# A change to a kernel

A Trainium2 kernel in Tile for eight cores. Each change is traced through the code before it is run; then its result is given, and at the end why.

## The inputs

From the reference program:

~~~python
D_MODEL = 1024
BATCH = 1
SEQ = 256
DEPTH = 2
N_MEM = 256
N_MIXERS = 2
N_CONV_LAYERS = (DEPTH + 1) // 2
N_NSA_LAYERS = DEPTH // 2
CONV_WIDTH = 3
NSA_HEADS = 16
NSA_HEAD_DIM = D_MODEL // NSA_HEADS
NSA_KV_GROUPS = 4
NSA_HPG = NSA_HEADS // NSA_KV_GROUPS
CMP_BLOCK = 32
CMP_STRIDE = 16
CMP_HIDDEN = 2 * NSA_HEAD_DIM
SEL_BLOCK = 64
SEL_TOPK = 16
SEL_FORCE = 1.0e4
WINDOW = 512
Q_BLOCK = 128
XATTN_HEADS = 4
XATTN_HEAD_DIM = 128
XATTN_WIDTH = XATTN_HEADS * XATTN_HEAD_DIM
MIX_WIDTH = D_MODEL + XATTN_WIDTH
CONV_IN_WIDTH = 3 * D_MODEL + XATTN_WIDTH
NSA_IN_WIDTH = (NSA_HEADS * NSA_HEAD_DIM + 6 * NSA_KV_GROUPS * NSA_HEAD_DIM
                + 3 * NSA_HEADS + XATTN_WIDTH)
FFN_HIDDEN = ((8 * D_MODEL + 3 * 256 - 1) // (3 * 256)) * 256
REL_BUCKETS = 32
REL_MAX_DIST = 128
RMS_EPS = 1e-6
NEG = -1e30
kernel_name = "hybrid_shortconv_nsa_interleaved"
_drawn_inputs = setup_float32
def setup_float32(seed: int = 0) -> dict:
    key = jax.random.key(0)
    ks = jax.random.split(key, 24)
    nrm = lambda k, shape, fan_in: jax.random.normal(k, shape, jnp.float32) * (fan_in ** -0.5)
    gain = lambda k, shape: 1.0 + 0.1 * jax.random.normal(k, shape, jnp.float32)
    return {
        "x": jax.random.normal(ks[0], (BATCH, SEQ, D_MODEL), jnp.float32),
        "mem": jax.random.normal(ks[1], (BATCH, N_MEM, D_MODEL), jnp.float32),
        "norm_mix_g": gain(ks[2], (DEPTH, D_MODEL)),
        "norm_mem_g": gain(ks[3], (DEPTH, D_MODEL)),
        "norm_ffn_g": gain(ks[4], (DEPTH, D_MODEL)),
        "norm_final_g": gain(ks[5], (D_MODEL,)),
        "w_in_conv": nrm(ks[6], (N_CONV_LAYERS, D_MODEL, CONV_IN_WIDTH), D_MODEL),
        "conv_w": nrm(ks[7], (N_CONV_LAYERS, CONV_WIDTH, D_MODEL), CONV_WIDTH),
        "w_in_nsa": nrm(ks[8], (N_NSA_LAYERS, D_MODEL, NSA_IN_WIDTH), D_MODEL),
        "cmp_pos_k": 0.1 * jax.random.normal(ks[9], (N_NSA_LAYERS, CMP_BLOCK, NSA_HEAD_DIM), jnp.float32),
        "cmp_w1_k": nrm(ks[10], (N_NSA_LAYERS, CMP_BLOCK * NSA_HEAD_DIM, CMP_HIDDEN), CMP_BLOCK * NSA_HEAD_DIM),
        "cmp_w2_k": nrm(ks[11], (N_NSA_LAYERS, CMP_HIDDEN, NSA_HEAD_DIM), CMP_HIDDEN),
        "cmp_pos_v": 0.1 * jax.random.normal(ks[12], (N_NSA_LAYERS, CMP_BLOCK, NSA_HEAD_DIM), jnp.float32),
        "cmp_w1_v": nrm(ks[13], (N_NSA_LAYERS, CMP_BLOCK * NSA_HEAD_DIM, CMP_HIDDEN), CMP_BLOCK * NSA_HEAD_DIM),
        "cmp_w2_v": nrm(ks[14], (N_NSA_LAYERS, CMP_HIDDEN, NSA_HEAD_DIM), CMP_HIDDEN),
        "rel_bias": 0.5 * jax.random.normal(ks[15], (REL_BUCKETS, NSA_HEADS), jnp.float32),
        "w_mem_kv": nrm(ks[16], (DEPTH, D_MODEL, 2 * XATTN_WIDTH), D_MODEL),
        "w_out": nrm(ks[17], (DEPTH, MIX_WIDTH, D_MODEL), MIX_WIDTH),
        "w_ffn_in": nrm(ks[18], (DEPTH, D_MODEL, 2 * FFN_HIDDEN), D_MODEL),
        "w_ffn_out": nrm(ks[19], (DEPTH, FFN_HIDDEN, D_MODEL), FFN_HIDDEN),
    }
def setup_float32(seed=0):
    import zlib
    import numpy as np
    out = dict(_drawn_inputs(seed))
    spreads = {}
    factors = {'norm_mem_g': 5.544,
     'cmp_pos_k': 64.0,
     'cmp_pos_v': 3.762,
     'cmp_w1_k': 4.014,
     'cmp_w2_k': 3.787,
     'rel_bias': 2.959}
    for name, (base, spread) in spreads.items():
        noise = np.random.default_rng([zlib.crc32(name.encode()), seed]).standard_normal(out[name].shape)
        drawn = base * np.exp(spread * noise) if base else spread * noise
        out[name] = __import__('jax').numpy.asarray(drawn.astype(out[name].dtype))
    for name, factor in factors.items():
        out[name] = (out[name] * factor).astype(out[name].dtype)
    return out
def setup_inputs():
    return {k: jnp.asarray(v).astype(jnp.bfloat16) for k, v in setup_float32(0).items()}
~~~

## The kernel

This version passes the check below. Parts that the changes do not touch are left out, as marked.

~~~python
import math
import numpy as np
from concourse import mybir, bass
A = mybir.AluOpType
AF = mybir.ActivationFunctionType
bf = mybir.dt.bfloat16
f32 = mybir.dt.float32
NEG = -1e30
EPS = 1e-6
def input_shard_spec():
    return {}
def _onehots():
    n = np.arange(512)
    nf = np.maximum(n, 1).astype(np.float32)
    large = 16 + (np.log(nf / np.float32(16)) / np.float32(math.log(8)) * np.float32(16)).astype(np.int32)
    bucket = np.where(n < 16, n, np.minimum(large, 31))
    fwd = np.zeros((33, 512), np.float32)
    rev = np.zeros((33, 512), np.float32)
    for i in range(512):
        d = i - 256
        fwd[bucket[d] if d >= 0 else 32, i] = 1.0
        d = 255 - i
        rev[bucket[d] if d >= 0 else 32, i] = 1.0
    return np.concatenate([fwd, rev], axis=1)
class _InOrder:
    def __init__(self, tc, eng):
        self._tc, self._eng = tc, eng
    def __getattr__(self, name):
        f = getattr(self._eng, name)
        if not callable(f):
            return f
        def call(*a, **k):
            r = f(*a, **k)
            if hasattr(r, "ins"):
                self._tc.keep_in_program_order(r)
            return r
        return call
def kernel(tc, ins, outs):
    nc = tc.nc
    out = outs[0]
    G = [list(range(8))]
    import ml_dtypes
    oh_dram = nc.inline_tensor(_onehots().astype(ml_dtypes.bfloat16))
    ud = nc.dram_tensor("u_rep", [2, 128, 512], bf)
    with tc.sbuf_pool(name="sb", bufs=1) as P, tc.sbuf_pool(name="wk", bufs=2) as W2, \
            tc.psum_pool(name="ps", bufs=5) as PS, tc.psum_pool(name="pt", bufs=2) as PT, \
            tc.psum_pool(name="pw", bufs=1) as PW:
        sb = lambda shape, dt, name: P.tile(shape, dt, name=name)
        wk = lambda shape, dt, name: W2.tile(shape, dt, name=name)
        bank = lambda: PS.tile([128, 512], f32, name="p")
        tbank = lambda: PT.tile([128, 8, 128], bf, name="t")
        T, V, S, PL, SP = (_InOrder(tc, e) for e in (nc.tensor, nc.vector, nc.scalar, nc.gpsimd, nc.sync))
        mm = T.matmul
        ex = []
        for l in range(4):
# ... lines 56 to 63 left out
        with tc.collective(replica_groups=G, shared_outs=[t[:] for e in ex for t in e[:3]],
                           shared_ins=[t[:] for e in ex for t in e[3:]], sems=24) as cc:
            kp = lambda ap: ap.rearrange("(k p) c -> p k c", p=128)
            def load(name, ap, shape):
                t = sb(shape, bf, name)
                SP.dma_start(out=t[:], in_=ap)
                return t
            x_sb = sb([128, 2, 1024], bf, "x_sb")
            mem_sb = sb([128, 2, 1024], bf, "mem_sb")
# ... lines 73 to 75 left out
            ident = sb([128, 128], bf, "ident")
# ... lines 77 to 79 left out
            identf = sb([128, 128], f32, "identf")
# ... lines 81 to 92 left out
            S.activation(one_[:], one_[:], AF.Exp)
            grp = pid // 2
            mhalf = sb([128, 4], f32, "mhalf")
            PL.memset(mhalf[:], -0.5)
            PL.memset(mhalf[:, 3:4], -1.0)
            fsc = sb([128, 2], f32, "fsc")
            PL.memset(fsc[:, 0:1], 4.0)
            PL.memset(fsc[:, 1:2], 2.0)
            nsc = sb([128, 3], f32, "nsc")
            PL.memset(nsc[:, 0:1], 1.0)
            PL.memset(nsc[:, 1:2], 64.0)
            PL.memset(nsc[:, 2:3], 4.0)
            ones = sb([128, 1], bf, "ones")
            PL.memset(ones[:], 1.0)
            vp = sb([128, 258], f32, "vp")
            PL.memset(vp[:, 0:2], 0.0)
            S.dma_start(out=grows0[0:8, :], in_=ins["norm_mix_g"][0].rearrange("(k p) -> k p", p=128))
            S.dma_start(out=grows0[8:24, :], in_=ins["norm_mem_g"].rearrange("l (k p) -> (l k) p", p=128))
            def load_wkv(l):
                t = sb([128, 8, 192], bf, f"wkv{l}")
                wm = kp(ins["w_mem_kv"][l])
                SP.dma_start(out=t[:, :, 0:128], in_=wm[:, :, bass.ds(grp * 128, 128)])
                SP.dma_start(out=t[:, :, 128:192], in_=wm[:, :, bass.ds(pid * 64 + 512, 64)])
                return t
            def load_wo(l):
                wt_ = load(f"wot{l}", ins["w_out"][l, bass.ds(pid * 128, 128), :], [128, 1024])
                wm_ = load(f"wom{l}", ins["w_out"][l, bass.ds(pid * 64 + 1024, 64), :], [64, 1024])
                return wt_, wm_
            def load_wi(l, gu):
                wf = kp(ins["w_ffn_in"][l])
                SP.dma_start(out=wfi[l][:, :, gu * 352:gu * 352 + 352], in_=wf[:, :, bass.ds(pid * 352 + 2816 * gu, 352)])
            def load_wfo(l):
                SP.dma_start(out=wfo[l][:, 0:2, :], in_=ins["w_ffn_out"][l, bass.ds(pid * 352, 256), :].rearrange("(k p) c -> p k c", p=128))
                SP.dma_start(out=wfo[l][0:96, 2, :], in_=ins["w_ffn_out"][l, bass.ds(pid * 352 + 256, 96), :])
            wns = kp(ins["w_in_nsa"][0])
            def load_wn_kv(ids):
                for i in ids:
                    dst = {0: 128, 1: 192, 2: 256, 4: 320, 3: 512, 5: 576}[i]
                    SP.dma_start(out=wn[:, :, dst:dst + 64], in_=wns[:, :, bass.ds(grp * 64 + 1024 + i * 256, 64)])
            def load_w1(i):
                nm = "kv"[i]
                SP.dma_start(out=w1[:, i], in_=ins[f"cmp_w1_{nm}"][0].rearrange("(j p) c -> p j c", p=128))
                for a in range(2):
                    SP.dma_start(out=w2[:, i, a, :], in_=ins[f"cmp_w2_{nm}"][0])
            def after(*aps):
                SP.keepalive_nop([SP.lower_ap(ap) for ap in aps])
# ... lines 139 to 146 left out
            wq0 = load("wq0", wcv[:, :, bass.ds(grp * 128 + 3072, 128)], [128, 8, 128])
            wB = sb([128, 3, 8, 128], bf, "wB")
            for i in (0, 1, 2):
                SP.dma_start(out=wB[:, i], in_=wcv[:, :, bass.ds(pid * 128 + i * 1024, 128)])
            wo = [load_wo(0), None]
            xcol = load("xcol", ins["x"][0, :, bass.ds(pid * 128, 128)].rearrange("(k p) c -> p k c", p=128), [128, 2, 128])
            wfi = [sb([128, 8, 704], bf, f"wfi{l}") for l in range(2)]
            wfo = [sb([128, 3, 1024], bf, f"wfo{l}") for l in range(2)]
            wn = sb([128, 8, 646], bf, "wn")
            wgate = sb([128, 8, 48], bf, "wgate")
            w1 = sb([128, 2, 16, 128], bf, "w1")
            w2 = sb([128, 2, 2, 64], bf, "w2")
            load_wi(0, 0)
            load_wi(0, 1)
            load_wfo(0)
            SP.dma_start(out=grows2[0:16, :], in_=ins["cmp_pos_k"][0].rearrange("(j a) d -> j (a d)", a=2))
            SP.dma_start(out=grows2[16:32, :], in_=ins["cmp_pos_v"][0].rearrange("(j a) d -> j (a d)", a=2))
            wkv.append(None)
            def loads_ffn0():
                after(ex[1][5][:])
                load_wn_kv((0, 1, 2, 4))
                SP.dma_start(out=wn[:, :, 384:512], in_=wns[:, :, bass.ds(grp * 128 + 2608, 128)])
                load_wn_kv((3, 5))
                SP.dma_start(out=wgate[:], in_=wns[:, :, 2560:2608])
                load_w1(0)
            def loads_nsa():
                after(ex[3][5][:])
                load_w1(1)
                wkv[1] = load_wkv(1)
                wo[1] = load_wo(1)
                load_wi(1, 0)
                load_wi(1, 1)
                load_wfo(1)
            def sumsq(src, dst, use_act):
                junk = wk([128, 1024], bf, "junk")
                if use_act:
                    S.activation(junk[:], src, AF.Square, accum_out=dst)
                else:
                    V.tensor_tensor_reduce(out=junk[:], in0=src, in1=src, scale=1.0, scalar=0.0,
                                           op0=A.mult, op1=A.add, accum_out=dst)
            def rms2(ss, r):
                V.tensor_scalar(ss[:], ss[:], 1.0 / 1024, EPS, op0=A.mult, op1=A.add)
                PL.tensor_tensor(r[:], ss[:], mhalf[:, 0:2], op=A.pow)
            wp = PW.tile([128, 512], f32, name="wp")
            def warm(n):
                for _ in range(n):
                    mm(wp[:], lhsT=ident[:], rhs=mem_sb[:, 0, 0:512], start=True, stop=True)
            tg = tbank()
            T.transpose(tg[:, 0, 0:24], grows0[:], ident[0:24, 0:24])
            gT = sb([128, 32], f32, "gT")
            gT1 = sb([128, 8], f32, "gT1")
            V.tensor_copy(gT[:, 0:24], tg[:, 0, 0:24])
            posT = sb([128, 32], bf, "posT")
            def gains_late():
                tg = tbank()
                T.transpose(tg[:, 0, 0:32], grows[0:32, :], ident[0:32, 0:32])
                V.tensor_copy(gT1[:], tg[:, 0, 24:32])
            def pos_late():
                tg = tbank()
                T.transpose(tg[:, 0, 0:32], grows2[:], ident[0:32, 0:32])
                S.copy(posT[:], tg[:, 0, 0:32])
            BT = [sb([128, 256], bf, f"BT{h}") for h in range(2)]
# ... lines 209 to 215 left out
            rx = sb([128, 2], f32, "rx")
# ... lines 217 to 230 left out
            def x_T(hf):
                t = tbank()
                for k in range(8):
                    T.transpose(t[:, k, :], x_sb[:, hf, k * 128:(k + 1) * 128], ident[:])
                return t
            def x_scale(hf, t):
                V.tensor_tensor(hn0[:, :, hf * 128:(hf + 1) * 128], t[:], gT[:, 0:8].unsqueeze(2).to_broadcast([128, 8, 128]), op=A.mult)
            def fold_kv(l, act=0):
                for k in range(8):
                    g = gT[:, 8 + 8 * l + k:9 + 8 * l + k]
                    if k < 8 - act:
                        V.tensor_scalar(wkv[l][:, k, :], wkv[l][:, k, :], g, None, op0=A.mult)
                    else:
                        S.activation(wkv[l][:, k, :], wkv[l][:, k, :], AF.Copy, scale=g)
            def xattn_kv(l):
                kT = sb([128, 2, 256], bf, f"xkT{l}")
                vN = sb([128, 2, 64], bf, f"xvN{l}")
                kn = wk([128, 2, 2, 128], bf, "kn")
                for m in range(2):
                    p = bank()
                    for k in range(8):
                        mm(p[:, 0:192], lhsT=memT[:, k, m * 128:(m + 1) * 128],
                           rhs=wkv[l][:, k, :], start=k == 0, stop=k == 7)
                    S.activation(kn[:, 0, m, :], p[:, 0:128], AF.Copy, scale=rm[:, m:m + 1])
                    S.activation(vN[:, m, :], p[:, 128:192], AF.Copy, scale=rm[:, m:m + 1])
                    V.scalar_tensor_tensor(kn[:, 1, m, :], in0=p[:, 0:128], scalar=rm[:, m:m + 1],
                                           in1=kn[:, 0, m, :], op0=A.mult, op1=A.subtract)
                return kT, vN, kn
            def xattn_kT(kv):
                kT, vN, kn = kv
                t = tbank()
                for i in range(2):
                    for m in range(2):
                        T.transpose(t[:, i * 2 + m, :], kn[:, i, m, :], ident[:])
                V.tensor_copy(kT[:].rearrange("p a b -> p (a b)"), t[:, 0:4, :].rearrange("p a b -> p (a b)"))
            SC = 128 ** -0.5
            def xattn(qT, kv, dst, psc, nsc):
                kT, vN, _ = kv
                p = bank()
                mm(p[:, 0:256], lhsT=qT[0], rhs=kT[:, 0, :], start=True, stop=False)
                mm(p[:, 0:256], lhsT=qT[0], rhs=kT[:, 1, :], start=False, stop=False)
                mm(p[:, 0:256], lhsT=qT[1], rhs=kT[:, 0, :], start=False, stop=True)
                m = wk([128, 1], f32, "xm")
                V.reduce_max(m[:], p[:, 0:256], axis=mybir.AxisListType.X)
                V.tensor_scalar(m[:], m[:], nsc, None, op0=A.mult)
                yield
                pr = wk([128, 256], bf, "xp")
                sm = wk([128, 1], f32, "xsum")
                S.activation(pr[:], p[:, 0:256], AF.Exp, bias=m[:], scale=psc, accum_out=sm[:])
                V.reciprocal(sm[:], sm[:])
                V.tensor_scalar(pr[:], pr[:], sm[:], None, op0=A.mult)
                yield
                t = tbank()
                for i in range(2):
                    T.transpose(t[:, i, :], pr[:, i * 128:(i + 1) * 128], ident[:])
                pT = wk([128, 2, 128], bf, "xpT")
                S.copy(pT[:], t[:, 0:2, :])
                for i in range(2):
                    mm(p[0:64, 256:384], lhsT=vN[:, i, :], rhs=pT[:, i, :], start=i == 0, stop=i == 1)
                S.copy(dst, p[0:64, 256:384])
            sem_i = [0]
            def bcast(dst, src, **kw):
                sem = cc.sems[sem_i[0]]
                sem_i[0] += 1
                n = cc.remote_dma_broadcast_einops(dst[:], src[:], remote_sem=sem, **kw)
                cc.wait_inc(sem, n, acquire=[dst[:]])
            hres = sb([128, 256], f32, "hres")
            GC = (3, 5, 4, 6)
            def send(l, hf, p0, p1):
                snd = ex[l * 2 + hf][3]
                S.copy(snd[:, 0:4, :].rearrange("p a b -> p (a b)"), p0[:])
                V.tensor_copy(snd[:, 4:8, :].rearrange("p a b -> p (a b)"), p1[:])
                bcast(ex[l * 2 + hf][0], snd, rearrange="R p S f -> S p R f")
            def reduce(l, hf):
# ... lines 305 to 319 left out
                bcast(ssr, ssb, repeat="R p f -> S p R f")
            def rstat(l, hf, sc, ex_col, n):
                u = wk([128, 1], f32, "u")
                V.reduce_sum(u[:], ex[l * 2 + hf][2][:].rearrange("p a b -> p (a b)"), axis=mybir.AxisListType.X)
                r = wk([128, 3], f32, "r3")
                if sc is None:
                    PL.tensor_tensor(r[:, 0:1], u[:], mhalf[:, 0:1], op=A.pow)
                else:
                    u3 = wk([128, 3], f32, "u3")
                    V.tensor_scalar(u3[:, 0:n], sc, u[:], None, op0=A.mult)
                    PL.tensor_tensor(r[:, 0:n], u3[:, 0:n], mhalf[:, ex_col:ex_col + n], op=A.pow)
                return r
            def mix_out(l, hf, tok, mo, wo):
                ps = [bank(), bank()]
                for s_, w, first in ((mo, wo[1], True), (tok, wo[0], False)):
                    for j in range(8):
                        mm(ps[j // 4][:, (j % 4) * 128:(j % 4 + 1) * 128], lhsT=w[:, j * 128:(j + 1) * 128],
                           rhs=s_, start=first and j % 4 == 0, stop=not first and j % 4 == 3)
                send(l, hf, ps[0], ps[1])
# ... lines 339 to 373 left out
            qT0 = sb([128, 2, 256], bf, "qT0")
            moT = [sb([64, 256], bf, f"moT{l}") for l in range(2)]
            cw = gT1[:, 0:3]
            kvs = [None, None]
            def bias_tables():
                for h in range(2):
                    p = bank()
                    mm(p[:], lhsT=tab[:, h:h + 1].to_broadcast([33, 128]), rhs=oh[:, 512:1024], start=True, stop=True)
                    u = wk([128, 512], bf, "urep")
                    S.copy(u[:], p[:])
                    SP.dma_start(out=ud[h], in_=u[:])
                p = bank()
                for hf in range(2):
                    for c in range(7 if hf == 0 else 15):
                        o = 256 + hf * 128 - (16 * c + 31)
                        mm(p[:, hf * 32 + c * 2:hf * 32 + c * 2 + 2], lhsT=oh[:, o:o + 128], rhs=tab[:], start=True, stop=True)
                for hf in range(2):
                    n = 7 if hf == 0 else 15
                    S.copy(Bc[:, hf, :, 0:n], p[:, hf * 32:hf * 32 + 2 * n].rearrange("p (c h) -> p h c", h=2))
            def bias_back():
                for h in range(2):
                    src = ud[h].rearrange("a b -> (a b)")[127:127 + 128 * 511].rearrange("(a b) -> a b", b=511)[:, 0:256]
                    SP.dma_start(out=BT[h][:], in_=src)
            psc = sb([128, 2], f32, "psc")
            nsc_ = sb([128, 2], f32, "nsc_")
            R1 = sb([128, 256], f32, "R1")
            R2 = sb([128, 256], f32, "R2")
            t0, t1 = x_T(0), x_T(1)
            warm(7)
            x_scale(0, t0)
            fold_kv(0, 4)
            x_scale(1, t1)
            rms2(ssx, rx)
            V.tensor_scalar(psc[:], rx[:], SC, None, op0=A.mult)
            V.tensor_scalar(nsc_[:], rx[:], -SC, None, op0=A.mult)
            kvs[0] = xattn_kv(0)
            def chan_proj(w):
                p = bank()
                for k in range(8):
                    mm(p[:, 0:256], lhsT=w[:, k, :], rhs=hn0[:, k, :], start=k == 0, stop=k == 7)
                return p[:, 0:256]
            p = chan_proj(wq0)
            S.copy(qT0[:, 0, :], p)
            V.tensor_tensor(qT0[:, 1, :], p, qT0[:, 0, :], op=A.subtract)
            xattn_kT(kvs[0])
            gains_late()
            p = bank()
            for hf in range(2):
                mm(p[:, hf * 128:(hf + 1) * 128], lhsT=rx[:, hf:hf + 1].to_broadcast([128, 128]), rhs=identf[:], start=True, stop=True)
            S.copy(R1[:], p[:, 0:256])
            S.activation(R2[:], p[:, 0:256], AF.Square)
            xa = [xattn((qT0[:, 0, hf * 128:hf * 128 + 128], qT0[:, 1, hf * 128:hf * 128 + 128]), kvs[0],
                        moT[0][:, hf * 128:hf * 128 + 128], psc[:, hf:hf + 1], nsc_[:, hf:hf + 1]) for hf in range(2)]
            cS = sb([128, 256], f32, "cS")
            bS = sb([128, 256], f32, "bS")
            cv = sb([128, 256], f32, "cv")
            next(xa[0])
            next(xa[1])
            p = chan_proj(wB[:, 0])
            V.tensor_tensor(bS[:], p, R1[:], op=A.mult)
            next(xa[0])
            next(xa[1])
            p = chan_proj(wB[:, 1])
            V.tensor_tensor(cS[:], p, R2[:], op=A.mult)
            for x_ in xa:
                for _ in x_:
                    pass
            p = chan_proj(wB[:, 2])
            V.tensor_tensor(vp[:, 2:258], p, cS[:], op=A.mult)
            V.tensor_scalar(cv[:], vp[:, 0:256], cw[:, 0:1], None, op0=A.mult)
            V.scalar_tensor_tensor(cv[:], in0=vp[:, 1:257], scalar=cw[:, 1:2], in1=cv[:], op0=A.mult, op1=A.add)
            V.scalar_tensor_tensor(cv[:], in0=vp[:, 2:258], scalar=cw[:, 2:3], in1=cv[:], op0=A.mult, op1=A.add)
            V.tensor_tensor(tokT[:], bS[:], cv[:], op=A.mult)
            bias_tables()
            SP.dma_start(out=wn[:, :, 0:128], in_=wns[:, :, bass.ds(pid * 128, 128)])
            bias_back()
            t = tbank()
            for hf in range(2):
                T.transpose(t[:, hf, :], xcol[:, hf, :], ident[:])
            S.copy(hres[:], t[:, 0:2, :].rearrange("p a b -> p (a b)"))
            hcon = sb([128, 5], f32, "hcon")
            hconB = sb([128, 2, 8], f32, "hconB")
            def pos_const():
                p = bank()
                for i in range(2):
                    for j in range(16):
                        mm(p[:, i:i + 1], lhsT=w1[:, i, j, :], rhs=posT[:, i * 16 + j:i * 16 + j + 1], start=j == 0, stop=j == 15)
                V.tensor_copy(hconB[:], p[:, 0:2].unsqueeze(2).to_broadcast([128, 2, 8]))
                ht = wk([128, 1], f32, "ht")
                S.activation(ht[:], hconB[:, 0, 0:1], AF.Tanh, scale=0.5)
                V.scalar_tensor_tensor(hcon[:, 4:5], in0=ht[:], scalar=1.0, in1=hconB[:, 0, 0:1], op0=A.add, op1=A.mult)
            QK = sb([128, 5, 256], bf, "QK")
            kvD = sb([128, 2, 258], bf, "kvD")
            vN = sb([128, 2, 128], bf, "vN")
            PL.memset(kvD[:, :, 0:1], 0.0)
            PL.memset(kvD[:, :, 256:258], 0.0)
            hmk = sb([128, 16], bf, "hmk")
            PL.memset(hmk[:], 0.0)
            hmv = sb([128, 2, 32], bf, "hmv")
# ... lines 473 to 475 left out
            for i in range(2):
                PL.memset(Vc[i][:], 0.0)
                PL.memset(Pc[i][:], 0.0)
            tok1 = sb([128, 256], bf, "tok1")
            def nsa(hf):
                sl = slice(hf * 128, (hf + 1) * 128)
                hT = ex[2 + hf][1]
                p0 = bank()
                for k in range(8):
                    mm(p0[:, 0:384], lhsT=hT[:, k, :], rhs=wn[:, k, 0:384], start=k == 0, stop=k == 7)
                r = rstat(1, hf, nsc[:], 0, 3)
                r1 = r[:, 0:1]
                nA = wk([128, 7, 128], bf, "nA")
                V.tensor_scalar(nA[:, 0:4, :].rearrange("p a (d c) -> p a d c", d=2),
                                p0[:, 0:256].rearrange("p (a c) -> p a c", a=4).unsqueeze(2).to_broadcast([128, 4, 2, 64]),
                                r1, None, op0=A.mult)
                V.tensor_scalar(nA[:, 4, :], p0[:, 256:384], r[:, 1:2], None, op0=A.mult)
                yield
                p1 = bank()
                for k in range(8):
                    mm(p1[:, 0:262], lhsT=hT[:, k, :], rhs=wn[:, k, 384:646], start=k == 0, stop=k == 7)
                gth = wk([128, 6], f32, "gth")
                S.activation(nA[:, 5, :], p1[:, 0:128], AF.Copy, scale=r1)
                S.activation(vN[:, hf, :], p1[:, 128:256], AF.Copy, scale=r1)
                S.activation(gth[:], p1[:, 256:262], AF.Tanh, scale=r[:, 2:3])
                V.scalar_tensor_tensor(nA[:, 6, :], in0=p1[:, 0:128], scalar=r1, in1=nA[:, 5, :], op0=A.mult, op1=A.subtract)
                V.tensor_scalar(gth[:], gth[:], 0.5, 0.5, op0=A.mult, op1=A.add)
                if hf == 0:
                    V.tensor_scalar(gth[:, 0:2], gth[:, 0:2], vmask[:], None, op0=A.mult)
                yield
                t = tbank()
                for i in (2, 3):
                    T.transpose(t[:, i, :], nA[:, i, :], ident[:])
                c0 = 1 + hf * 128
                V.tensor_copy(kvD[0:64, :, c0:c0 + 128], t[0:64, 2:4, :])
                V.tensor_copy(kvD[64:128, :, c0 - 1:c0 + 127], t[64:128, 2:4, :])
                t = tbank()
                for n, i in enumerate((0, 1, 4, 5, 6)):
                    T.transpose(t[:, n, :], nA[:, i, :], ident[:])
                S.copy(QK[:, :, sl], t[:, 0:5, :])
                yield
                b0 = 0 if hf == 0 else 7
                nk = 128 * (hf + 1)
                p = bank()
                mm(p[:, 0:16], lhsT=identf[:], rhs=hconB[:].rearrange("p a b -> p (a b)"), start=True, stop=False)
                for i in range(2):
                    for j in range(16):
                        st = 1 + 16 * b0 + 2 * j
                        nb = 8 if hf else 7
                        mm(p[:, i * 8:i * 8 + nb], lhsT=w1[:, i, j, :],
                           rhs=kvD[:, i, st:st + 16 * (nb - 1) + 1:16], start=False, stop=i == 1 and j == 15)
                pS = [bank(), bank()]
                for h in range(2):
                    for b in range(2):
                        hp = slice(b * 64, b * 64 + 64)
                        mm(pS[b][:, h * 256:h * 256 + nk], lhsT=QK[hp, h, sl], rhs=QK[hp, 2, 0:nk], start=True, stop=True)
                hth = wk([128, 2, 8], f32, "hth")
                S.activation(hth[:].rearrange("p a b -> p (a b)"), p[:, 0:16], AF.Tanh, scale=0.5)
                hx = wk([128, 2, 8], f32, "hx")
                V.scalar_tensor_tensor(hx[:].rearrange("p a b -> p (a b)"), in0=hth[:].rearrange("p a b -> p (a b)"), scalar=1.0,
                                       in1=p[:, 0:16], op0=A.add, op1=A.mult)
                V.tensor_scalar(hmk[:, b0:b0 + 8], hx[:, 0, :], hcon[:, 4:5], None, op0=A.subtract)
                V.tensor_copy(hmv[:, :, b0:b0 + 8], hx[:, 1, :].unsqueeze(1).to_broadcast([128, 2, 8]))
                mx = wk([128, 6], f32, "mx")
                sm = wk([128, 6], f32, "sm")
                L = wk([128, 2, 2, 256], f32, "L")
                Lc = wk([128, 2, 16], f32, "Lc")
                Pr = wk([128, 2, 2, 256], bf, "Pr")
                Pcx = wk([128, 2, 16], f32, "Pcx")
                for b in range(2):
                    for h in range(2):
                        ci = 2 + b * 2 + h
                        V.tensor_tensor_reduce(out=L[:, h, b, 0:nk], in0=pS[b][:, h * 256:h * 256 + nk], in1=BT[h][:, 256 - nk:256],
                                               scale=1.0, scalar=-3e38, op0=A.add, op1=A.max, accum_out=mx[:, ci:ci + 1])
                    V.tensor_scalar(mx[:, 2 + 2 * b:4 + 2 * b], mx[:, 2 + 2 * b:4 + 2 * b], -1.0, None, op0=A.mult)
                yield
                p = bank()
                mm(p[:, 0:16], lhsT=w2[:, 0].rearrange("p a b -> p (a b)"), rhs=hmk[:], start=True, stop=True)
                mm(p[0:64, 128:256], lhsT=hmv[:].rearrange("p a b -> p (a b)"), rhs=w2[:, 1].rearrange("p a b -> p (a b)"), start=True, stop=True)
                kc2 = wk([128, 16], bf, "kc2")
                S.mul(kc2[:], p[:, 0:16], 1.0 / 32)
                S.mul(Vc[hf][0:16, 0:64], p[0:16, 128:192], 0.5)
                S.mul(Vc[hf][32:48, 64:128], p[32:48, 192:256], 0.5)
                for b in range(2):
                    for h in range(2):
                        ci = 2 + b * 2 + h
                        S.activation(Pr[:, h, b, 0:nk], L[:, h, b, 0:nk], AF.Exp, bias=mx[:, ci:ci + 1], scale=1.0, accum_out=sm[:, ci:ci + 1])
                yield
                p = bank()
                for h in range(2):
                    mm(p[:, h * 16:h * 16 + 16], lhsT=QK[:, h, sl], rhs=kc2[:], start=True, stop=True)
                for h in range(2):
                    V.tensor_tensor_reduce(out=Lc[:, h, :], in0=p[:, h * 16:h * 16 + 16], in1=Bc[:, hf, h, :],
                                           scale=1.0, scalar=-3e38, op0=A.add, op1=A.max, accum_out=mx[:, h:h + 1])
                V.tensor_scalar(mx[:, 0:2], mx[:, 0:2], -1.0, None, op0=A.mult)
                for h in range(2):
                    S.activation(Pcx[:, h, :], Lc[:, h, :], AF.Exp, bias=mx[:, h:h + 1], scale=1.0, accum_out=sm[:, h:h + 1])
                xa = xattn((QK[:, 3, sl], QK[:, 4, sl]), kvs[1], moT[1][:, sl], SC, -SC)
                next(xa)
                next(xa)
                yield
                V.reciprocal(sm[:], sm[:])
                V.tensor_tensor(sm[:], sm[:], gth[:], op=A.mult)
                for h in range(2):
                    for b in range(2):
                        ci = 2 + b * 2 + h
                        V.tensor_scalar(Pr[:, h, b, 0:nk], Pr[:, h, b, 0:nk], sm[:, ci:ci + 1], None, op0=A.mult)
                for h in range(2):
# ... lines 584 to 613 left out
            def final(hf):
                r = rstat(3, hf, None, 0, 1)
                hT = ex[6 + hf][1]
                t = tbank()
                for k in range(8):
                    T.transpose(t[:, k, :], hT[:, k, :], ident[:])
                o = wk([128, 1024], bf, "junk")
                tf = t[:].rearrange("p a b -> p (a b)")
                V.tensor_scalar(o[:, 0:512], tf[:, 0:512], r[:, 0:1], None, op0=A.mult)
                S.activation(o[:, 512:1024], tf[:, 512:1024], AF.Copy, scale=r[:, 0:1])
                SP.dma_start(out=out[0, hf * 128:(hf + 1) * 128, :], in_=o[:])
            def half(hf):
                sl = slice(hf * 128, (hf + 1) * 128)
                mix_out(0, hf, tokT[:, sl], moT[0][:, sl], wo[0])
                yield
                reduce(0, hf)
                yield
                yield from ffn(1, hf, 0)
                yield from nsa(hf)
                yield from ffn(3, hf, 1)
                final(hf)
                yield
            gens = [half(0), half(1)]
            def run(s):
                for ch in s:
                    if ch == "w":
                        warm(1)
                    else:
                        next(gens[0 if ch == "A" else 1], 0)
            run("ABwwwAwwwBww")
            loads_ffn0()
            run("AABABABBwwAwwwBww")
            loads_nsa()
            PL.tensor_copy(wn[:, :, 640:646].rearrange("p k (b h) -> p k b h", h=2),
                           wgate[:].rearrange("p k (b h) -> p k b h", h=16)[:, :, :, bass.ds(pidp * 2, 2)])
            run("AABAB")
            pos_late()
            pos_const()
            run("ABABB")
            fold_kv(1, 4)
            kvs[1] = xattn_kv(1)
            xattn_kT(kvs[1])
            run("AwBwAwBwAwBwAwBwABwAwwwBww")
            run("AABABABBwwAwwwBwww")
            run("ABABABAB")
~~~

## The check

Each version is built for the chip and then run in the instruction-level simulator with its race detector on. The run must end, and the outputs must be finite and agree with the reference within bounds. A version can fail by a data race, a semaphore race, a deadlock, NaN or inf, wrong values, a read of memory that it has not written, or a refusal by the build. The simulator fills memory that was never written with NaN and refuses most reads of bytes that still belong to an earlier tile. Tile gives a tile its slot at its first write; tiles of one tag take their slots in the order in which the code first writes them, while other ready work may be reordered; a deadlock over slots is found when the kernel is built. The race detector takes semaphore waits and drains, with what follows from them, as order. Queue order serves between TensorE's matmuls and transposes, except in the row-tile case below; on another engine it does not order a compute instruction's write after an earlier compute instruction's read, whatever the distance. It also counts as data races, when nothing orders them, two engines on one PSUM bank and 32-partition quadrant, reads included; two matmuls from different row tiles of one tiling mode into one bank and quadrant; and two Pool instructions in which different Q7 cores both read or both write the same 16 partitions, the cores being counted from each operand's start partition. A wait on an engine's compute instruction covers its earlier compute instructions. Most reads of SBUF or PSUM bytes last written under another tensor's name are refused, padding included.

## Change 1, to the kernel above

~~~diff
--- before.py
+++ after.py
@@ -43,8 +43,7 @@
     oh_dram = nc.inline_tensor(_onehots().astype(ml_dtypes.bfloat16))
     ud = nc.dram_tensor("u_rep", [2, 128, 512], bf)
     with tc.sbuf_pool(name="sb", bufs=1) as P, tc.sbuf_pool(name="wk", bufs=2) as W2, \
-            tc.psum_pool(name="ps", bufs=5) as PS, tc.psum_pool(name="pt", bufs=2) as PT, \
-            tc.psum_pool(name="pw", bufs=1) as PW:
+            tc.psum_pool(name="ps", bufs=6) as PS, tc.psum_pool(name="pt", bufs=2) as PT:
         sb = lambda shape, dt, name: P.tile(shape, dt, name=name)
         wk = lambda shape, dt, name: W2.tile(shape, dt, name=name)
         bank = lambda: PS.tile([128, 512], f32, name="p")
@@ -100,8 +99,8 @@
             PL.memset(fsc[:, 1:2], 2.0)
             nsc = sb([128, 3], f32, "nsc")
             PL.memset(nsc[:, 0:1], 1.0)
-            PL.memset(nsc[:, 1:2], 64.0)
-            PL.memset(nsc[:, 2:3], 4.0)
+            PL.memset(nsc[:, 1:2], 4.0)
+            PL.memset(nsc[:, 2:3], 128.0)
             ones = sb([128, 1], bf, "ones")
             PL.memset(ones[:], 1.0)
             vp = sb([128, 258], f32, "vp")
@@ -156,15 +155,16 @@
             wgate = sb([128, 8, 48], bf, "wgate")
             w1 = sb([128, 2, 16, 128], bf, "w1")
             w2 = sb([128, 2, 2, 64], bf, "w2")
+            wkv.append(load_wkv(1))
             load_wi(0, 0)
             load_wi(0, 1)
-            load_wfo(0)
             SP.dma_start(out=grows2[0:16, :], in_=ins["cmp_pos_k"][0].rearrange("(j a) d -> j (a d)", a=2))
             SP.dma_start(out=grows2[16:32, :], in_=ins["cmp_pos_v"][0].rearrange("(j a) d -> j (a d)", a=2))
-            wkv.append(None)
             def loads_ffn0():
                 after(ex[1][5][:])
-                load_wn_kv((0, 1, 2, 4))
+                load_wfo(0)
+                SP.dma_start(out=wn[:, :, 0:128], in_=wns[:, :, bass.ds(pid * 128, 128)])
+                load_wn_kv((2, 4, 0, 1))
                 SP.dma_start(out=wn[:, :, 384:512], in_=wns[:, :, bass.ds(grp * 128 + 2608, 128)])
                 load_wn_kv((3, 5))
                 SP.dma_start(out=wgate[:], in_=wns[:, :, 2560:2608])
@@ -172,7 +172,6 @@
             def loads_nsa():
                 after(ex[3][5][:])
                 load_w1(1)
-                wkv[1] = load_wkv(1)
                 wo[1] = load_wo(1)
                 load_wi(1, 0)
                 load_wi(1, 1)
@@ -187,10 +186,6 @@
             def rms2(ss, r):
                 V.tensor_scalar(ss[:], ss[:], 1.0 / 1024, EPS, op0=A.mult, op1=A.add)
                 PL.tensor_tensor(r[:], ss[:], mhalf[:, 0:2], op=A.pow)
-            wp = PW.tile([128, 512], f32, name="wp")
-            def warm(n):
-                for _ in range(n):
-                    mm(wp[:], lhsT=ident[:], rhs=mem_sb[:, 0, 0:512], start=True, stop=True)
             tg = tbank()
             T.transpose(tg[:, 0, 0:24], grows0[:], ident[0:24, 0:24])
             gT = sb([128, 32], f32, "gT")
@@ -238,7 +233,9 @@
             def fold_kv(l, act=0):
                 for k in range(8):
                     g = gT[:, 8 + 8 * l + k:9 + 8 * l + k]
-                    if k < 8 - act:
+                    if l:
+                        PL.tensor_scalar(wkv[l][:, k, :], wkv[l][:, k, :], g, None, op0=A.mult)
+                    elif k < 8 - act:
                         V.tensor_scalar(wkv[l][:, k, :], wkv[l][:, k, :], g, None, op0=A.mult)
                     else:
                         S.activation(wkv[l][:, k, :], wkv[l][:, k, :], AF.Copy, scale=g)
@@ -264,7 +261,7 @@
                         T.transpose(t[:, i * 2 + m, :], kn[:, i, m, :], ident[:])
                 V.tensor_copy(kT[:].rearrange("p a b -> p (a b)"), t[:, 0:4, :].rearrange("p a b -> p (a b)"))
             SC = 128 ** -0.5
-            def xattn(qT, kv, dst, psc, nsc):
+            def xattn(qT, kv, dst, psc):
                 kT, vN, _ = kv
                 p = bank()
                 mm(p[:, 0:256], lhsT=qT[0], rhs=kT[:, 0, :], start=True, stop=False)
@@ -272,7 +269,7 @@
                 mm(p[:, 0:256], lhsT=qT[1], rhs=kT[:, 0, :], start=False, stop=True)
                 m = wk([128, 1], f32, "xm")
                 V.reduce_max(m[:], p[:, 0:256], axis=mybir.AxisListType.X)
-                V.tensor_scalar(m[:], m[:], nsc, None, op0=A.mult)
+                V.tensor_scalar(m[:], m[:], psc, -1.0, op0=A.mult, op1=A.mult)
                 yield
                 pr = wk([128, 256], bf, "xp")
                 sm = wk([128, 1], f32, "xsum")
@@ -380,7 +377,7 @@
                     p = bank()
                     mm(p[:], lhsT=tab[:, h:h + 1].to_broadcast([33, 128]), rhs=oh[:, 512:1024], start=True, stop=True)
                     u = wk([128, 512], bf, "urep")
-                    S.copy(u[:], p[:])
+                    S.mul(u[:], p[:], 8.0)
                     SP.dma_start(out=ud[h], in_=u[:])
                 p = bank()
                 for hf in range(2):
@@ -395,18 +392,16 @@
                     src = ud[h].rearrange("a b -> (a b)")[127:127 + 128 * 511].rearrange("(a b) -> a b", b=511)[:, 0:256]
                     SP.dma_start(out=BT[h][:], in_=src)
             psc = sb([128, 2], f32, "psc")
-            nsc_ = sb([128, 2], f32, "nsc_")
             R1 = sb([128, 256], f32, "R1")
             R2 = sb([128, 256], f32, "R2")
             t0, t1 = x_T(0), x_T(1)
-            warm(7)
             x_scale(0, t0)
             fold_kv(0, 4)
             x_scale(1, t1)
             rms2(ssx, rx)
             V.tensor_scalar(psc[:], rx[:], SC, None, op0=A.mult)
-            V.tensor_scalar(nsc_[:], rx[:], -SC, None, op0=A.mult)
             kvs[0] = xattn_kv(0)
+            fold_kv(1)
             def chan_proj(w):
                 p = bank()
                 for k in range(8):
@@ -423,7 +418,7 @@
             S.copy(R1[:], p[:, 0:256])
             S.activation(R2[:], p[:, 0:256], AF.Square)
             xa = [xattn((qT0[:, 0, hf * 128:hf * 128 + 128], qT0[:, 1, hf * 128:hf * 128 + 128]), kvs[0],
-                        moT[0][:, hf * 128:hf * 128 + 128], psc[:, hf:hf + 1], nsc_[:, hf:hf + 1]) for hf in range(2)]
+                        moT[0][:, hf * 128:hf * 128 + 128], psc[:, hf:hf + 1]) for hf in range(2)]
             cS = sb([128, 256], f32, "cS")
             bS = sb([128, 256], f32, "bS")
             cv = sb([128, 256], f32, "cv")
@@ -435,17 +430,16 @@
             next(xa[1])
             p = chan_proj(wB[:, 1])
             V.tensor_tensor(cS[:], p, R2[:], op=A.mult)
+            p = chan_proj(wB[:, 2])
             for x_ in xa:
                 for _ in x_:
                     pass
-            p = chan_proj(wB[:, 2])
             V.tensor_tensor(vp[:, 2:258], p, cS[:], op=A.mult)
             V.tensor_scalar(cv[:], vp[:, 0:256], cw[:, 0:1], None, op0=A.mult)
             V.scalar_tensor_tensor(cv[:], in0=vp[:, 1:257], scalar=cw[:, 1:2], in1=cv[:], op0=A.mult, op1=A.add)
             V.scalar_tensor_tensor(cv[:], in0=vp[:, 2:258], scalar=cw[:, 2:3], in1=cv[:], op0=A.mult, op1=A.add)
             V.tensor_tensor(tokT[:], bS[:], cv[:], op=A.mult)
             bias_tables()
-            SP.dma_start(out=wn[:, :, 0:128], in_=wns[:, :, bass.ds(pid * 128, 128)])
             bias_back()
             t = tbank()
             for hf in range(2):
@@ -479,63 +473,52 @@
             tok1 = sb([128, 256], bf, "tok1")
             def nsa(hf):
                 sl = slice(hf * 128, (hf + 1) * 128)
+                c0 = 1 + hf * 128
                 hT = ex[2 + hf][1]
-                p0 = bank()
-                for k in range(8):
-                    mm(p0[:, 0:384], lhsT=hT[:, k, :], rhs=wn[:, k, 0:384], start=k == 0, stop=k == 7)
+                def chan(p, i, w):
+                    for k in range(8):
+                        mm(p[:, i * 128:(i + 1) * 128], lhsT=w(k), rhs=hT[:, k, :], start=k == 0, stop=k == 7)
+                twice = lambda o: lambda k: wn[:, k, o:o + 64].unsqueeze(1).to_broadcast([128, 2, 64])
                 r = rstat(1, hf, nsc[:], 0, 3)
-                r1 = r[:, 0:1]
-                nA = wk([128, 7, 128], bf, "nA")
-                V.tensor_scalar(nA[:, 0:4, :].rearrange("p a (d c) -> p a d c", d=2),
-                                p0[:, 0:256].rearrange("p (a c) -> p a c", a=4).unsqueeze(2).to_broadcast([128, 4, 2, 64]),
-                                r1, None, op0=A.mult)
-                V.tensor_scalar(nA[:, 4, :], p0[:, 256:384], r[:, 1:2], None, op0=A.mult)
-                yield
-                p1 = bank()
-                for k in range(8):
-                    mm(p1[:, 0:262], lhsT=hT[:, k, :], rhs=wn[:, k, 384:646], start=k == 0, stop=k == 7)
+                pq = bank()
+                chan(pq, 0, twice(0))
+                chan(pq, 1, twice(64))
+                chan(pq, 2, lambda k: wn[:, k, 256:384])
+                pR = bank()
+                mm(pR[:, 0:128], lhsT=r[:, 0:1].to_broadcast([128, 128]), rhs=identf[:], start=True, stop=True)
+                R = wk([128, 128], f32, "Rn")
+                S.copy(R[:], pR[:, 0:128])
+                V.tensor_tensor(QK[:, 0:3, sl], pq[:, 0:384].rearrange("p (a b) -> p a b", a=3),
+                                R[:].unsqueeze(1).to_broadcast([128, 3, 128]), op=A.mult)
+                yield
+                pk = bank()
+                chan(pk, 0, twice(128))
+                chan(pk, 1, twice(192))
+                for a in range(2):
+                    V.tensor_tensor(kvD[a * 64:a * 64 + 64, :, c0 - a:c0 - a + 128],
+                                    pk[a * 64:a * 64 + 64, 0:256].rearrange("p (a b) -> p a b", a=2),
+                                    R[a * 64:a * 64 + 64].unsqueeze(1).to_broadcast([64, 2, 128]), op=A.mult)
+                yield
+                p1, px = bank(), bank()
+                for k in range(8):
+                    mm(p1[:, 0:134], lhsT=hT[:, k, :], rhs=wn[:, k, 512:646], start=k == 0, stop=k == 7)
+                chan(px, 0, lambda k: wn[:, k, 384:512])
                 gth = wk([128, 6], f32, "gth")
-                S.activation(nA[:, 5, :], p1[:, 0:128], AF.Copy, scale=r1)
-                S.activation(vN[:, hf, :], p1[:, 128:256], AF.Copy, scale=r1)
-                S.activation(gth[:], p1[:, 256:262], AF.Tanh, scale=r[:, 2:3])
-                V.scalar_tensor_tensor(nA[:, 6, :], in0=p1[:, 0:128], scalar=r1, in1=nA[:, 5, :], op0=A.mult, op1=A.subtract)
+                S.activation(vN[:, hf, :], p1[:, 0:128], AF.Copy, scale=r[:, 0:1])
+                S.activation(gth[:], p1[:, 128:134], AF.Tanh, scale=r[:, 1:2])
+                S.copy(QK[:, 3, sl], px[:, 0:128])
+                V.tensor_tensor(QK[:, 4, sl], px[:, 0:128], QK[:, 3, sl], op=A.subtract)
                 V.tensor_scalar(gth[:], gth[:], 0.5, 0.5, op0=A.mult, op1=A.add)
                 if hf == 0:
                     V.tensor_scalar(gth[:, 0:2], gth[:, 0:2], vmask[:], None, op0=A.mult)
                 yield
-                t = tbank()
-                for i in (2, 3):
-                    T.transpose(t[:, i, :], nA[:, i, :], ident[:])
-                c0 = 1 + hf * 128
-                V.tensor_copy(kvD[0:64, :, c0:c0 + 128], t[0:64, 2:4, :])
-                V.tensor_copy(kvD[64:128, :, c0 - 1:c0 + 127], t[64:128, 2:4, :])
-                t = tbank()
-                for n, i in enumerate((0, 1, 4, 5, 6)):
-                    T.transpose(t[:, n, :], nA[:, i, :], ident[:])
-                S.copy(QK[:, :, sl], t[:, 0:5, :])
-                yield
                 b0 = 0 if hf == 0 else 7
                 nk = 128 * (hf + 1)
-                p = bank()
-                mm(p[:, 0:16], lhsT=identf[:], rhs=hconB[:].rearrange("p a b -> p (a b)"), start=True, stop=False)
-                for i in range(2):
-                    for j in range(16):
-                        st = 1 + 16 * b0 + 2 * j
-                        nb = 8 if hf else 7
-                        mm(p[:, i * 8:i * 8 + nb], lhsT=w1[:, i, j, :],
-                           rhs=kvD[:, i, st:st + 16 * (nb - 1) + 1:16], start=False, stop=i == 1 and j == 15)
                 pS = [bank(), bank()]
-                for h in range(2):
-                    for b in range(2):
+                for b in range(2):
+                    for h in range(2):
                         hp = slice(b * 64, b * 64 + 64)
                         mm(pS[b][:, h * 256:h * 256 + nk], lhsT=QK[hp, h, sl], rhs=QK[hp, 2, 0:nk], start=True, stop=True)
-                hth = wk([128, 2, 8], f32, "hth")
-                S.activation(hth[:].rearrange("p a b -> p (a b)"), p[:, 0:16], AF.Tanh, scale=0.5)
-                hx = wk([128, 2, 8], f32, "hx")
-                V.scalar_tensor_tensor(hx[:].rearrange("p a b -> p (a b)"), in0=hth[:].rearrange("p a b -> p (a b)"), scalar=1.0,
-                                       in1=p[:, 0:16], op0=A.add, op1=A.mult)
-                V.tensor_scalar(hmk[:, b0:b0 + 8], hx[:, 0, :], hcon[:, 4:5], None, op0=A.subtract)
-                V.tensor_copy(hmv[:, :, b0:b0 + 8], hx[:, 1, :].unsqueeze(1).to_broadcast([128, 2, 8]))
                 mx = wk([128, 6], f32, "mx")
                 sm = wk([128, 6], f32, "sm")
                 L = wk([128, 2, 2, 256], f32, "L")
@@ -547,7 +530,28 @@
                         ci = 2 + b * 2 + h
                         V.tensor_tensor_reduce(out=L[:, h, b, 0:nk], in0=pS[b][:, h * 256:h * 256 + nk], in1=BT[h][:, 256 - nk:256],
                                                scale=1.0, scalar=-3e38, op0=A.add, op1=A.max, accum_out=mx[:, ci:ci + 1])
-                    V.tensor_scalar(mx[:, 2 + 2 * b:4 + 2 * b], mx[:, 2 + 2 * b:4 + 2 * b], -1.0, None, op0=A.mult)
+                    V.tensor_scalar(mx[:, 2 + 2 * b:4 + 2 * b], mx[:, 2 + 2 * b:4 + 2 * b], -0.125, None, op0=A.mult)
+                yield
+                for b in range(2):
+                    for h in range(2):
+                        ci = 2 + b * 2 + h
+                        S.activation(Pr[:, h, b, 0:nk], L[:, h, b, 0:nk], AF.Exp, bias=mx[:, ci:ci + 1], scale=0.125, accum_out=sm[:, ci:ci + 1])
+                yield
+                p = bank()
+                mm(p[:, 0:16], lhsT=identf[:], rhs=hconB[:].rearrange("p a b -> p (a b)"), start=True, stop=False)
+                for i in range(2):
+                    for j in range(16):
+                        st = 1 + 16 * b0 + 2 * j
+                        nb = 8 if hf else 7
+                        mm(p[:, i * 8:i * 8 + nb], lhsT=w1[:, i, j, :],
+                           rhs=kvD[:, i, st:st + 16 * (nb - 1) + 1:16], start=False, stop=i == 1 and j == 15)
+                hth = wk([128, 2, 8], f32, "hth")
+                S.activation(hth[:].rearrange("p a b -> p (a b)"), p[:, 0:16], AF.Tanh, scale=0.5)
+                hx = wk([128, 2, 8], f32, "hx")
+                V.scalar_tensor_tensor(hx[:].rearrange("p a b -> p (a b)"), in0=hth[:].rearrange("p a b -> p (a b)"), scalar=1.0,
+                                       in1=p[:, 0:16], op0=A.add, op1=A.mult)
+                V.tensor_scalar(hmk[:, b0:b0 + 8], hx[:, 0, :], hcon[:, 4:5], None, op0=A.subtract)
+                V.tensor_copy(hmv[:, :, b0:b0 + 8], hx[:, 1, :].unsqueeze(1).to_broadcast([128, 2, 8]))
                 yield
                 p = bank()
                 mm(p[:, 0:16], lhsT=w2[:, 0].rearrange("p a b -> p (a b)"), rhs=hmk[:], start=True, stop=True)
@@ -556,10 +560,6 @@
                 S.mul(kc2[:], p[:, 0:16], 1.0 / 32)
                 S.mul(Vc[hf][0:16, 0:64], p[0:16, 128:192], 0.5)
                 S.mul(Vc[hf][32:48, 64:128], p[32:48, 192:256], 0.5)
-                for b in range(2):
-                    for h in range(2):
-                        ci = 2 + b * 2 + h
-                        S.activation(Pr[:, h, b, 0:nk], L[:, h, b, 0:nk], AF.Exp, bias=mx[:, ci:ci + 1], scale=1.0, accum_out=sm[:, ci:ci + 1])
                 yield
                 p = bank()
                 for h in range(2):
@@ -570,7 +570,7 @@
                 V.tensor_scalar(mx[:, 0:2], mx[:, 0:2], -1.0, None, op0=A.mult)
                 for h in range(2):
                     S.activation(Pcx[:, h, :], Lc[:, h, :], AF.Exp, bias=mx[:, h:h + 1], scale=1.0, accum_out=sm[:, h:h + 1])
-                xa = xattn((QK[:, 3, sl], QK[:, 4, sl]), kvs[1], moT[1][:, sl], SC, -SC)
+                xa = xattn((QK[:, 3, sl], QK[:, 4, sl]), kvs[1], moT[1][:, sl], r[:, 2:3])
                 next(xa)
                 next(xa)
                 yield
@@ -636,23 +636,21 @@
             gens = [half(0), half(1)]
             def run(s):
                 for ch in s:
-                    if ch == "w":
-                        warm(1)
-                    else:
-                        next(gens[0 if ch == "A" else 1], 0)
-            run("ABwwwAwwwBww")
+                    next(gens[0 if ch == "A" else 1], 0)
+            run("AB")
+            kvs[1] = xattn_kv(1)
+            run("A")
+            xattn_kT(kvs[1])
+            run("B")
             loads_ffn0()
-            run("AABABABBwwAwwwBww")
+            run("AABABABBAB")
             loads_nsa()
             PL.tensor_copy(wn[:, :, 640:646].rearrange("p k (b h) -> p k b h", h=2),
                            wgate[:].rearrange("p k (b h) -> p k b h", h=16)[:, :, :, bass.ds(pidp * 2, 2)])
-            run("AABAB")
+            run("AAABA")
             pos_late()
             pos_const()
-            run("ABABB")
-            fold_kv(1, 4)
-            kvs[1] = xattn_kv(1)
-            xattn_kT(kvs[1])
-            run("AwBwAwBwAwBwAwBwABwAwwwBww")
-            run("AABABABBwwAwwwBwww")
+            run("BABABABABABABABABABAB")
+            run("B")
+            run("AABABABBAB")
             run("ABABABAB")
~~~

### Trace

1. The hunks, in order.
   - Pools: `ps` goes from 5 to 6 banks, and `pw` (one bank, `wp`) and every `warm` go.
   - `nsc`: columns become 1, 4, 128.
   - Loads: `load_wkv(1)` moves early. `load_wfo(0)` and `wn[:, :, 0:128]` move behind `after(ex[1][5][:])`, and the `load_wn_kv` order changes.
   - `fold_kv`: layer 1 runs on Pool and is called after `xattn_kv(0)`.
   - `xattn`: loses `nsc`; the factor is `psc` and then -1.0.
   - `bias_tables`: `u` is scaled by 8.
   - Projection: `chan_proj(wB[:, 2])` is issued before the attention generators drain.
   - `nsa`: projections come out channel-major into `pq`, `pk`, `px`; new tile `Rn`; `nA` and its transposes go; stages are reordered.
   - `run`: strings change, and `xattn_kv(1)` and `xattn_kT` move early.

2. PSUM space. Before, 5 + 2 + 1 = 8 banks; after, 6 + 2 = 8. A `tbank` is 8·128·2 = 2048 B, one bank. The eight banks of the Trainium skill's page PSUM — Partial Sum Buffer are exactly filled. In SBUF, `nA` frees 1792 B in each of two slots and `Rn` takes 512 B in each of two. `nsc_` goes too, so the footprint shrinks.

3. Does `wkv[1]` exist before its uses? `wkv.append(load_wkv(1))` replaces `wkv.append(None)`, so the index is the same. The fold multiplies slice k by `gT[:, 16 + k]`, columns 16 to 23. `V.tensor_copy(gT[:, 0:24], ...)` writes these well before. `fold_kv(1)` is issued once, and the later call is removed, so there is no double gain. The Pool operands are SBUF only. Each starts at partition 0, so every core keeps its own 16 partitions. `xattn_kv(1)` reads the slices on TensorE, a dependency Tile tracks across engines.

4. The weights moved behind `after(ex[1][5][:])`. `loads_ffn0()` is issued after both halves have run `reduce(0, hf)`, as before. `wfo[0]` and `wn` are read in `ffn(1, ...)` and `nsa`, issued later, so each load precedes its reader in the text. The column map 0→128, 1→192, 2→256, 4→320 is unchanged; only the order differs. Does removing the `wn` DMA between `ud` write and `bias_back` remove an order? Queue position never ordered `bias_back`'s read of `ud` after the write, and the waits come from Tile's tracking of `ud`, which still sees both.

5. `xattn` arithmetic. The old bias was max·(-SC·r); the new one is max·psc·(-1) with psc = SC·r. Layer 0 passes `psc[:, hf:hf + 1]`. Layer 1 passes `r[:, 2:3]` = (128·u)^-0.5, which is u^-0.5·128^-0.5 = r·SC. The query is now unscaled in `px`, split into `QK[:, 3]` and its remainder `QK[:, 4]`. The score tile has tokens on partitions, so the per-partition factor is the right axis. The values agree.

6. Gate scale. Old column 2 was (4u)^-0.5 = r/2. The new column 1 holds 4, and `AF.Tanh, scale=r[:, 1:2]` reads it. Gates sit in `wn` columns 640:646; with the product starting at 512 they are 128:134, as read. `vN` is 512:640, or 0:128, also as read.

7. Attention scale. Keys formerly took (64u)^-0.5 = r/8. Now query and keys both take r, so scores are 8 times larger. `BT` is 8 times larger through `S.mul(u[:], p[:], 8.0)`. The sum is 8(s + b), the bias -0.125·max and the exponent scale 0.125, giving the same softmax. A mask near -1e30 becomes -8e30, finite in bf16 and fp32. The compressed branch uses `Bc`, made from `tab` without the 8, with `kc2` still at 1/32 and queries still at r. It is unchanged.

8. Channel-major projection. `twice(0)` gives stationary columns [2, 64] with step 0 on the first, so partitions 0–63 and 64–127 both hold head 0, as the transposed duplicate did. M = 128 and N = 128; slices 0, 1, 2 occupy columns 0:384 of one bank. Does each `start` ruin the previous slice? It clears written-bits, not data, and groups run one after another: k = 0 starts, k = 7 stops, then the next slice. All close correctly. Whether the builder takes a three-dimensional stationary pattern is not stated; `tab[:, h:h + 1].to_broadcast([33, 128])` shows a zero step accepted in two dimensions. The free size is 128, so a shape rule is the one remaining doubt.

9. `pR` is r spread over columns times `identf`, so every partition holds r[n], matching a token-on-columns layout. `R` multiplies `pq` viewed [128, 3, 128]. One input is PSUM and one SBUF, within VectorE's one-PSUM-input rule.

10. `kvD`. For half 0, c0 = 1: a = 0 writes columns 1:129 on partitions 0–63, a = 1 writes 0:128 on 64–127. For half 1, c0 = 129: columns 129:257 and 128:256. These equal the old copies. All three operands start at partition 64 for a = 1. Compression reads, half 0: j = 0 gives 1..97, j = 8 gives 17..113, j = 15 gives 31..127. Half 1: the last is 143 + 112 = 255. Every byte has been written or zeroed.

11. Row tiles. `pS[0]` receives only partitions 0–63 operands and `pS[1]` only 64–127, so no bank sees two row tiles at once. Swapping the loops keeps that.

12. Slots of two-buffer tags. `r` now lives until the attention stage. Printed `rstat` takers are `nsa` and `final`; a use in `ffn` is left out. Half A takes its `nsa` tile before B, and A's next taker comes after A's attention stage, so the tile it waits on has no later reader in the text. `Rn` has two takers for two slots. `kn` of layer 1 takes its second slot. Layer 0's projection holds two attention banks and one for `p`; the later values stage reuses the attention bank, so six suffice.

13. Schedule. Printed `nsa` yields go from 6 to 8. The middle strings held A 11, B 11; now A gets 4 + 10 = 14 and B 1 + 11 + 1 = 13. B grows by exactly two, and A by three, so A leads by one more; `next(gens[...], 0)` tolerates an exhausted generator. `pos_const` precedes the compression stage, now the sixth, and A has had only four steps by then. `wgate` is gathered before these steps. A stays ahead, so half 1 reads A's `QK` and `kvD` after they are issued. The stages inside `ffn`, `reduce` and the end of `nsa` are left out.

14. `hmk` and `hmv`: A writes 0:8, B 7:15, with A still earlier, so column 7 ends with B's value. If B's write preceded A's read, half 0 would see eight later blocks; A's table is only filled for seven blocks.

15. Weighing. No printed line yields a race, an unwritten read or a changed value. The riskiest new access is `twice(o)` as a stationary operand; its 128 columns match the output's 128 partitions. Next is the longer life of `r`, closed by A's attention stage preceding the next taker. The left-out stages keep some doubt about slots. The forecast is a pass.

Verdict before the run: it passes the check (chance of passing: 77 in 100).

### Result

The version was refused by the build.

~~~text
AssertionError: matmul: the stationary operand (lhsT) lowers to [[5168, 128], [0, 2], [1, 64]], which must be a [K, M] pattern with exactly one free dimension (got 3 dims including the partition dim); slice or rearrange lhsT so its free dims merge (the compiler back end: "RHS AP can only have one free dimension")
~~~

## Trying a fix

Step 8's doubt is the fault: `twice(o)` lowers to `[[5168, 128], [0, 2], [1, 64]]`, a row of 8·646 = 5168 elements and two free dimensions where one is allowed. Each stationary read needs 64 plain columns; a second matmul group on partitions 64–127 supplies the copy without another SBUF tile.

~~~diff
--- before.py
+++ after.py
@@ -479,9 +479,13 @@
                     for k in range(8):
                         mm(p[:, i * 128:(i + 1) * 128], lhsT=w(k), rhs=hT[:, k, :], start=k == 0, stop=k == 7)
-                twice = lambda o: lambda k: wn[:, k, o:o + 64].unsqueeze(1).to_broadcast([128, 2, 64])
+                def twice(p, i, o):
+                    for a in range(2):
+                        for k in range(8):
+                            mm(p[a * 64:a * 64 + 64, i * 128:(i + 1) * 128], lhsT=wn[:, k, o:o + 64],
+                               rhs=hT[:, k, :], start=k == 0, stop=k == 7)
                 r = rstat(1, hf, nsc[:], 0, 3)
                 pq = bank()
-                chan(pq, 0, twice(0))
-                chan(pq, 1, twice(64))
+                twice(pq, 0, 0)
+                twice(pq, 1, 64)
                 chan(pq, 2, lambda k: wn[:, k, 256:384])
                 pR = bank()
@@ -493,6 +497,6 @@
                 yield
                 pk = bank()
-                chan(pk, 0, twice(128))
-                chan(pk, 1, twice(192))
+                twice(pk, 0, 128)
+                twice(pk, 1, 192)
                 for a in range(2):
                     V.tensor_tensor(kvD[a * 64:a * 64 + 64, :, c0 - a:c0 - a + 128],
~~~

All four uses of `twice` now read `[128, 64]` weights with one free dimension. Both halves contract over 128 partitions, so they share a row tile; each group finishes before the next starts, and a later start clears only written-bits. The PSUM and SBUF totals stay. Output at partition 64 is a new column position for these projections. The refusal may also have hidden a slot deadlock or another fault in the reordered stages. Chance of passing: 77 in 100.

The patched version passed the check.

The pass confirms that splitting each duplicated projection into two 64-column groups cures the fault; the patched version was not run on a chip. "Each stationary read needs 64 plain columns" is too strong: 128 columns already duplicated in SBUF would also have one free dimension. The patch keeps the change and gives up the single eight-matmul group per duplicated slice: 64 matmuls replace 32 in each half.

## Why change 1 failed

The deciding rule is the build's, quoted in its message: a matmul's stationary operand is a [K, M] pattern with exactly one free dimension. These two free dims merge only where the outer step equals the inner count times the inner step; here that would be 64, and the broadcast makes it 0. Before the change the duplication was done by `V.tensor_scalar` into `nA`, outside any matmul, and `wn` was read as the moving operand.

On a chip. The build refuses this version, so no program exists and nothing reaches a chip.

The trace in hindsight. Step 8 formed the right pattern but left its legality as "the one remaining doubt". Its support, `tab[:, h:h + 1].to_broadcast([33, 128])`, has a single free dimension of step 0 and so says nothing about two. The printed code showed the difference: the other printed stationaries have one free dimension or merge into one, such as `w2[:, 0].rearrange("p a b -> p (a b)")`.

Step 15 then named `twice(o)` the riskiest access but weighed only its column count, which was not what the build refused, so its forecast of a pass was false. The patched version keeps the channel-major layout with plain 64-column slices, so the layout itself was not at fault.

To carry over. When a change puts a broadcast or multi-dimensional view into a matmul's `lhsT`, lower it to [step, count] pairs and check that the free dims merge into one; an accepted step-0 operand with a single free dimension does not cover the case.
